# A change to a kernel

A Trainium2 kernel in Tile for eight cores. Each change is traced through the code before it is run; then its result is given, and at the end why.

## The inputs

From the reference program:

~~~python
D_MODEL = 2048
BATCH = 1
SEQ = 1024
DEPTH = 1
D_MIX = D_MODEL
SB_HEADS = 8
SB_HEAD_DIM = 128
SB_WIDTH = SB_HEADS * SB_HEAD_DIM
DF_HEADS = 8
DF_QK_DIM = 64
DF_V_DIM = 2 * DF_QK_DIM
DF_WIDTH = DF_HEADS * DF_V_DIM
ROPE_DIM = DF_QK_DIM // 4
ROPE_THETA = 500000.0
PLE_DIM = 256
Q_BLOCK = 128
NORM_EPS = 1e-6
SUBLN_EPS = 1e-5
LAMBDA_STD = 0.1
IN_SIZES = (SB_WIDTH, SB_WIDTH, SB_WIDTH, SB_WIDTH,
            DF_HEADS * 2 * DF_QK_DIM, DF_HEADS * 2 * DF_QK_DIM,
            DF_WIDTH, DF_WIDTH)
IN_COLS = sum(IN_SIZES)
kernel_name = "hybrid_stickbreak_diffattn_ple"
_drawn_inputs = setup_float32
def setup_float32(seed: int = 0) -> dict:
    key = jax.random.key(0)
    ks = jax.random.split(key, 16)
    f32 = jnp.float32
    nrm = lambda k, shape, scale: jax.random.normal(k, shape, f32) * scale
    return {
        "x": nrm(ks[0], (BATCH, SEQ, D_MODEL), 1.0),
        "p": nrm(ks[1], (DEPTH, BATCH, SEQ, PLE_DIM), 1.0),
        "norm_mix_g": 1.0 + nrm(ks[2], (DEPTH, D_MODEL), 0.02),
        "w_in": nrm(ks[3], (DEPTH, D_MODEL, IN_COLS), D_MODEL ** -0.5),
        "lambda_q1": nrm(ks[4], (DEPTH, DF_QK_DIM), LAMBDA_STD),
        "lambda_k1": nrm(ks[5], (DEPTH, DF_QK_DIM), LAMBDA_STD),
        "lambda_q2": nrm(ks[6], (DEPTH, DF_QK_DIM), LAMBDA_STD),
        "lambda_k2": nrm(ks[7], (DEPTH, DF_QK_DIM), LAMBDA_STD),
        "subln_g": 1.0 + nrm(ks[8], (DEPTH, DF_V_DIM), 0.02),
        "w_out": nrm(ks[9], (DEPTH, D_MIX, D_MODEL), D_MIX ** -0.5),
        "norm_ple_g": 1.0 + nrm(ks[10], (DEPTH, D_MODEL), 0.02),
        "w_ple_gate": nrm(ks[11], (DEPTH, D_MODEL, D_MODEL), D_MODEL ** -0.5),
        "w_ple_proj": nrm(ks[12], (DEPTH, PLE_DIM, D_MODEL), PLE_DIM ** -0.5),
        "norm_final_g": 1.0 + nrm(ks[13], (D_MODEL,), 0.02),
    }
def setup_float32(seed=0):
    import zlib
    import numpy as np
    out = dict(_drawn_inputs(seed))
    spreads = {}
    factors = {'norm_mix_g': 3.93,
     'lambda_k1': 6.312,
     'lambda_q2': 6.707,
     'subln_g': 69.371,
     'norm_ple_g': 200.0,
     'norm_final_g': 21.283,
     'p': 3.172,
     'w_ple_gate': 4.517,
     'w_ple_proj': 3.175}
    for name, (base, spread) in spreads.items():
        noise = np.random.default_rng([zlib.crc32(name.encode()), seed]).standard_normal(out[name].shape)
        drawn = base * np.exp(spread * noise) if base else spread * noise
        out[name] = __import__('jax').numpy.asarray(drawn.astype(out[name].dtype))
    for name, factor in factors.items():
        out[name] = (out[name] * factor).astype(out[name].dtype)
    return out
def setup_inputs():
    return {k: jnp.asarray(v).astype(jnp.bfloat16) for k, v in setup_float32(0).items()}
~~~

## The kernel

This version passes the check below. Parts that the changes do not touch are left out, as marked.

~~~python
import ml_dtypes
import numpy as np
import concourse.bass as bass
from concourse.libnrt import PhysicalAddress, get_dma_mask_from_physical, logical_to_physical_core_id
from concourse import mybir
F32 = mybir.dt.float32
BF16 = mybir.dt.bfloat16
F16 = mybir.dt.float16
AF = mybir.ActivationFunctionType
OP = mybir.AluOpType
AX = mybir.AxisListType
CORES = ("core_a", "core_b", "hbm")
S = 1024
D = 2048
NT = 8
KB = 16
# ... lines 17 to 22 left out
def _chip(arm):
    node = arm.node_id_4
    first = arm.logical - arm.logical % 8
    taken, to = 0, []
    phys = [logical_to_physical_core_id(first + r, node, trn_type="TRN2") for r in range(8)]
    free = {r: get_dma_mask_from_physical(arm.pa.phys, ph) for r, ph in enumerate(phys)}
# ... lines 29 to 33 left out
    for r in range(8):
        to.append((PhysicalAddress.from_phys(phys[r], node_id=node), masks[r]))
# ... lines 36 to 40 left out
def _rope_tables():
    inv = (500000.0 ** (-np.arange(0, 16, 2, dtype=np.float32) / 16.0)).astype(np.float32)
    ang = (np.arange(S, dtype=np.float32)[:, None] * inv[None, :]).astype(np.float32)
    c, s = np.cos(ang).T, np.sin(ang).T
    cos = np.ones((128, S), np.float32)
    sin = np.zeros((128, S), np.float32)
# ... lines 47 to 56 left out
def kernel(tc, ins, outs):
    nc = tc.nc
    x, p, w_in = ins["x"], ins["p"], ins["w_in"]
# ... lines 60 to 62 left out
    cos_d = nc.inline_tensor(cos_np, name="rope_cos")
    sin_d = nc.inline_tensor(sin_np, name="rope_sin")
# ... lines 65 to 67 left out
    tri_d = nc.inline_tensor(tri_np.astype(ml_dtypes.bfloat16), name="tri_tab")
    from contextlib import ExitStack
    with ExitStack() as st:
        big = st.enter_context(tc.tile_pool(name="big", bufs=1))
        con = st.enter_context(tc.tile_pool(name="con", bufs=1))
        tmp = st.enter_context(tc.tile_pool(name="tmp", bufs=2))
        sml = st.enter_context(tc.tile_pool(name="sml", bufs=4))
        psm = st.enter_context(tc.tile_pool(name="psm", bufs=2, space=bass.MemoryType.PSUM))
        K = 1024
        xT = [big.tile([128, S], BF16, name=f"xT{k}", tag=f"xT{k}", offset=k * 2 * K) for k in range(KB)]
        o = 32 * K
        wseg = {}
        for nm in ("sbk", "sbq", "dfk", "dfq", "sbg", "dfg"):
            wseg[nm] = big.tile([128, KB, 128], BF16, name="w" + nm, tag="w" + nm, offset=o)
            o += 4 * K
        wv = big.tile([128, KB, 256], BF16, name="wv", tag="wv", offset=o)
        o = 64 * K
        wo = [None] * KB
        for k in range(8):
            wo[k] = big.tile([128, D], BF16, name=f"wo{k}", tag=f"wo{k}", offset=o)
            o += 4 * K
        od = o
        xr = [big.tile([128, 2, S], BF16, name=f"xr{j}", tag=f"xr{j}", offset=od + (j % 4) * 4 * K) for j in range(8)]
        acc_a = big.tile([128, S], F32, name="acc_a", tag="acc_a", offset=od + 16 * K)
        acc_b = big.tile([128, S], F32, name="acc_b", tag="acc_b", offset=od + 20 * K)
        accb = big.tile([128, S], BF16, name="accb", tag="accb", offset=od + 24 * K)
        aoff = {}
        cur = 128 * K
        def at(nm, shape, dt, nbytes):
            nonlocal cur
            t = big.tile(shape, dt, name=nm, tag=nm, offset=cur)
            aoff[nm] = cur
            cur += nbytes
            return t
        def small(ap, shape, nm, dt=BF16, eng=None):
            t = con.tile(shape, dt, name=nm, tag=nm)
            (eng or nc.sync).dma_start(out=t[:], in_=ap)
            return t
        SEG = dict(sbq=0, sbk=1, sbv=2, sbg=3, dfq=4, dfk=5, dfv=6, dfg=7)
        w_r = w_in[0].rearrange("(kb p) n -> p kb n", p=128)
        def wsl(nm):
            return w_r[:, :, bass.ds(pid * 128 + SEG[nm] * 1024, 128)]
        gm_b = small(ins["norm_mix_g"][0].rearrange("(kb p) -> p kb", p=128), [128, KB], "gm_b", eng=nc.scalar)
        eye_f = small(eye_d[:, :], [128, 128], "eye_f", F32, nc.scalar)
        wst = []
        for j in range(8):
            if j % 2 == 0:
                for nm in ("sbk", "sbq"):
                    nc.sync.dma_start(out=wseg[nm][:, 2 * j:2 * j + 4, :], in_=wsl(nm)[:, 2 * j:2 * j + 4, :])
            nc.sync.dma_start_transpose(out=xr[j][:], in_=x[0, :, j * 256:(j + 1) * 256])
        nc.sync.dma_start(out=wv[:, :, 0:128], in_=wsl("sbv"))
        nc.sync.dma_start(out=wv[:, :, 128:256], in_=wsl("dfv"))
        for nm in ("dfk", "dfq"):
            nc.sync.dma_start(out=wseg[nm][:], in_=wsl(nm))
        cosT = big.tile([128, S], F32, name="cosT", tag="cosT", offset=od)
        sinT = big.tile([128, S], F32, name="sinT", tag="sinT", offset=od + 4 * K)
        wple = big.tile([128, 2, D], BF16, name="wple", tag="wple", offset=od + 24 * K)
        eye_b = con.tile([128, 128], BF16, name="eye_b")
        nc.vector.tensor_copy(eye_b[:], eye_f[:])
        gm = con.tile([128, KB], F32, name="gm")
        nc.vector.tensor_copy(gm[:], gm_b[:])
        ones = con.tile([128, 128], BF16, name="ones")
        nc.vector.memset(ones[:], 1.0)
        rstd = con.tile([128, NT], F32, name="rstd")
        qT = at("qT", [128, S], BF16, 2 * K)
        kT = at("kT", [128, S], BF16, 2 * K)
        sil_s = at("sil_s", [128, S], BF16, 2 * K)
        mix_s = at("mix_s", [128, S], BF16, 2 * K)
        rstd_bc = at("rstd_bc", [128, S], F32, 4 * K)
        qz = [at(f"qz{c}", [128, S], F16, 2 * K) for c in range(2)]
        kd = at("kd", [128, S], F16, 2 * K)
        sil_d = at("sil_d", [128, S], BF16, 2 * K)
        mix_d = at("mix_d", [128, S], BF16, 2 * K)
        v_sb = [at(f"v{t}", [128, 256], BF16, 512) for t in range(NT)]
        mhalf = con.tile([128, 1], F32, name="mhalf")
        nc.vector.memset(mhalf[:], -0.5)
        def rsqrt_pool(dst, ssum, n, eps):
            v = sml.tile([128, 1], F32, name="v", tag="v")
            nc.gpsimd.tensor_scalar(out=v[:], in0=ssum, scalar1=1.0 / n, scalar2=eps, op0=OP.mult, op1=OP.add)
            nc.gpsimd.tensor_tensor(out=dst, in0=v[:], in1=mhalf[:], op=OP.pow)
# ... lines 148 to 195 stand in the diff
            sg = tmp.tile([128, 512], F32, name="sg", tag="gs", bufs=3)
            nc.scalar.activation(sg[:], gs[:], AF.Tanh, scale=0.5)
            nc.gpsimd.tensor_scalar(out=gs[:], in0=gs[:], scalar1=0.5, scalar2=None, op0=OP.mult)
            nc.gpsimd.tensor_tensor(out=sg[:], in0=gs[:], in1=sg[:], op=OP.mult)
            nc.vector.tensor_tensor(out=dst[:, sl], in0=gs[:], in1=sg[:], op=OP.add)
        def proj_v(t):
            ps = psm.tile([128, 256], F32, name="pv", tag="p")
# ... lines 203 to 229 stand in the diff
                c1 = min(W, c0 + 512)
                nc.tensor.matmul(z[:, c0:c1], qT[:, i * 128:(i + 1) * 128], kT[:, c0:c1], start=True, stop=True)
            nb = tmp.tile([128, S], F32, name="nb", tag="f4")
            nc.scalar.activation(nb[:, 0:W], z[:, 0:W], AF.Tanh, scale=-0.5 * SB_SCALE)
            nc.vector.tensor_scalar(out=nb[:, 0:W], in0=nb[:, 0:W], scalar1=0.5, scalar2=0.5, op0=OP.mult, op1=OP.add)
            nc.gpsimd.affine_select(out=nb[:, i * 128:W], in_=nb[:, i * 128:W], pattern=[[-1, 128]],
                                    compare_op=OP.is_gt, fill=1.0, base=0, channel_multiplier=1)
            P = tmp.tile([128, S + 8], F32, name="P", tag="P")
# ... lines 238 to 258 stand in the diff
            nm = sml.tile([128, 2], F32, name="nm", tag="nm")
            for c in range(2):
                s = psm.tile([128, S], F32, name="s", tag="s")
                for c0 in range(0, W, 512):
                    c1 = min(W, c0 + 512)
                    last = c1 == W
# ... lines 265 to 283 stand in the diff
            ss = sml.tile([128, 1], F32, name="ss2", tag="ss")
            jk = tmp.tile([128, 128], F32, name="jk", tag="rb")
# ... lines 286 to 309 stand in the diff
        sub_b = small(ins["subln_g"][0].rearrange("(p o) -> p o", o=1), [128, 1], "sub_b")
        gsub = con.tile([128, 1], F32, name="gsub")
        nc.vector.tensor_scalar(out=gsub[:], in0=sub_b[:], scalar1=1.0 - LAMBDA_INIT, scalar2=None, op0=OP.mult)
        for nm in ("sbg", "dfg"):
# ... lines 314 to 326 stand in the diff
                    me, to = _chip(arm)
                    cc.remote_dma_fused([
                        bass.RemoteDMATransfer(
                            dma_engine_mask=mask, srcs=[src[:, r * 128:(r + 1) * 128]],
# ... lines 331 to 336 stand in the diff
        for c in range(2):
            nc.vector.scalar_tensor_tensor(out=jl[:], in0=lam_t[:, 2 * c, :], scalar=1.0, in1=lam_t[:, 2 * c + 1, :],
                                           op0=OP.mult, op1=OP.mult, accum_out=d12[:, c:c + 1])
# ... lines 340 to 396 stand in the diff
        for cb in range(4):
            cs = slice(cb * 512, (cb + 1) * 512)
            for k in range(8):
                nc.tensor.matmul(acc[cb], rec_d[:, k, :], wo[8 + k][:, cs], start=False, stop=(k == 7))
            nc.vector.tensor_tensor(out=hh[:, cs], in0=acc[cb], in1=xl[:, cs], op=OP.add)
            hg = tmp.tile([128, 512], BF16, name="hg", tag="q0")
            nc.vector.tensor_tensor(out=hg[:], in0=hh[:, cs], in1=gple[:, cs], op=OP.mult)
            jk = tmp.tile([128, 512], F32, name="jk2", tag="gs", bufs=3)
            nc.scalar.activation(jk[:], hh[:, cs], AF.Square, accum_out=ss4[:, cb:cb + 1])
            tp = psm.tile([128, 4, 128], BF16, name="htp", tag="t", bufs=1)
            for j in range(4):
                nc.tensor.transpose(tp[:, j, :], hg[:, j * 128:(j + 1) * 128], eye_b[:])
            nc.scalar.activation(hT[:, cb * 4:(cb + 1) * 4, :], tp[:], AF.Copy)
        sst = con.tile([128, 1], F32, name="sst")
        nc.vector.reduce_sum(out=sst[:], in_=ss4[:], axis=AX.X)
        rple = con.tile([128, 1], F32, name="rple")
        rsqrt_pool(rple[:], sst[:], D, 1e-6)
        nc.gpsimd.tensor_scalar(out=rple[:], in0=rple[:], scalar1=0.5, scalar2=None, op0=OP.mult)
        gfin = big.tile([128, D], BF16, name="gfin", tag="gfin", offset=od)
        nc.sync.dma_start(out=gfin[:], in_=ins["norm_final_g"][:].rearrange("(o d) -> o d", o=1).to_broadcast([128, D]))
        g01 = psm.tile([128, 2, 512], F32, name="g01", tag="s")
        g23 = psm.tile([128, 2, 512], F32, name="g23", tag="s")
        gac = [g01[:, 0, :], g01[:, 1, :], g23[:, 0, :], g23[:, 1, :]]
        h2g = big.tile([128, D], F32, name="h2g", tag="h2g", offset=aoff["rstd_bc"])
        st4 = con.tile([128, 4], F32, name="st4")
        for cb in range(4):
            for k in range(8):
                nc.tensor.matmul(gac[cb], hT[:, k, :], wg[k][:, cb * 512:(cb + 1) * 512], start=(k == 0), stop=False)
        for cb in range(4):
            cs = slice(cb * 512, (cb + 1) * 512)
            for k in range(8, KB):
                nc.tensor.matmul(gac[cb], hT[:, k, :], wg[k][:, cs], start=False, stop=(k == KB - 1))
            sg = tmp.tile([128, 512], F32, name="sg2", tag="gs", bufs=3)
            nc.scalar.activation(sg[:], gac[cb], AF.Tanh, scale=rple[:])
            nc.vector.scalar_tensor_tensor(out=sg[:], in0=sg[:], scalar=1.0, in1=ple[:, cs], op0=OP.add, op1=OP.mult)
            nc.vector.tensor_tensor(out=hh[:, cs], in0=hh[:, cs], in1=sg[:], op=OP.add)
            jk = tmp.tile([128, 512], F32, name="jk3", tag="gs", bufs=3)
            nc.scalar.activation(jk[:], hh[:, cs], AF.Square, accum_out=st4[:, cb:cb + 1])
            nc.gpsimd.tensor_tensor(out=h2g[:, cs], in0=hh[:, cs], in1=gfin[:, cs], op=OP.mult)
        stt = con.tile([128, 1], F32, name="stt")
        nc.vector.reduce_sum(out=stt[:], in_=st4[:], axis=AX.X)
        rfin = con.tile([128, 1], F32, name="rfin")
        rsqrt_pool(rfin[:], stt[:], D, 1e-6)
# ... lines 440 to 445 stand in the diff
                me = arm.logical % 8
                if me:
                    pa, mask = _to_first(arm)
                    cc.remote_dma(every[:, me, :], res[:], remote_sem=cc.sems[0], pid=pa.pnc, routing_id=pa.rid,
                                  dma_engine_mask=mask)
                else:
                    cc.wait_entry_barrier(synchronizes=[every[:]])
                    n = 0
                    for r in range(1, 8):
                        ph = logical_to_physical_core_id(arm.logical + r, arm.node_id_4, trn_type="TRN2")
                        n += bin(get_dma_mask_from_physical(ph, arm.pa.phys)).count("1")
                    nc.sync.dma_start(out=out[0, 0:128, :], in_=res[:])
                    cc.wait_inc(cc.sems[0], n, acquire=[every[:]])
                    for r in range(1, 8):
                        nc.sync.dma_start(out=out[0, r * 128:(r + 1) * 128, :], in_=every[:, r, :])
~~~

## The check

Each version is built for the chip and then run in the instruction-level simulator with its race detector on. The run must end, and the outputs must be finite and agree with the reference within bounds. A version can fail by a data race, a semaphore race, a deadlock, NaN or inf, wrong values, a read of memory that it has not written, or a refusal by the build. The simulator fills memory that was never written with NaN and refuses most reads of bytes that still belong to an earlier tile. Tile gives a tile its slot at its first write; tiles of one tag take their slots in the order in which the code first writes them, while other ready work may be reordered; a deadlock over slots is found when the kernel is built. The race detector takes semaphore waits and drains, with what follows from them, as order. Queue order serves between TensorE's matmuls and transposes, except in the row-tile case below; on another engine it does not order a compute instruction's write after an earlier compute instruction's read, whatever the distance. It also counts as data races, when nothing orders them, two engines on one PSUM bank and 32-partition quadrant, reads included; two matmuls from different row tiles of one tiling mode into one bank and quadrant; and two Pool instructions in which different Q7 cores both read or both write the same 16 partitions, the cores being counted from each operand's start partition. A wait on an engine's compute instruction covers its earlier compute instructions. Most reads of SBUF or PSUM bytes last written under another tensor's name are refused, padding included.

## Change 1, to the kernel above

~~~diff
--- before.py
+++ after.py
@@ -148,48 +148,58 @@
         def startup():
             kps = psm.tile([128, S], F32, name="kps", tag="s")
             qps = psm.tile([128, S], F32, name="qps", tag="s")
+            sqs = []
             for kb in range(KB):
                 raw = xr[kb // 2][:, kb % 2, :]
                 nc.vector.tensor_scalar(out=xT[kb][:], in0=raw, scalar1=gm[:, kb:kb + 1], scalar2=None, op0=OP.mult)
-                own = kb in (1, 3, 5, 7, 9)
                 if kb < 2:
-                    nc.scalar.activation((acc_b if own else acc_a)[:], raw, AF.Square)
+                    nc.scalar.activation((acc_b if kb else acc_a)[:], raw, AF.Square)
                 else:
-                    sq = tmp.tile([128, S], BF16, name="sq", tag="w2", bufs=3)
+                    sq = tmp.tile([128, S], BF16, name="sq", tag="w2", bufs=4)
                     nc.scalar.activation(sq[:], raw, AF.Square)
-                    if own:
+                    if kb in (3, 5, 7, 9):
                         nc.gpsimd.tensor_tensor(out=acc_b[:], in0=acc_b[:], in1=sq[:], op=OP.add)
+                    elif kb < 12:
+                        nc.vector.tensor_tensor(out=acc_a[:], in0=acc_a[:], in1=sq[:], op=OP.add)
                     else:
-                        dst = accb if kb == KB - 1 else acc_a
-                        nc.vector.tensor_tensor(out=dst[:], in0=acc_a[:], in1=sq[:], op=OP.add)
-                if kb == 12:
-                    nc.vector.tensor_tensor(out=acc_a[:], in0=acc_a[:], in1=acc_b[:], op=OP.add)
+                        sqs.append(sq)
+                if kb == 13:
+                    nc.vector.tensor_tensor(out=accb[:], in0=acc_a[:], in1=acc_b[:], op=OP.add)
+                    sqs.append(accb)
                 for nm, ps in (("sbk", kps), ("sbq", qps)):
                     for h in range(2):
                         sl = slice(h * 512, (h + 1) * 512)
                         nc.tensor.matmul(ps[:, sl], wseg[nm][:, kb, :], xT[kb][:, sl], start=(kb == 0), stop=(kb == KB - 1))
+            fill(1.0)
             rc_ps = psm.tile([128, NT], F32, name="rc_ps", tag="av", bufs=1)
             for t in range(NT):
-                nc.tensor.matmul(rc_ps[:, t:t + 1], accb[:, t * 128:(t + 1) * 128], ones[:, 0:1], start=True, stop=True)
+                for n, sq in enumerate(sqs):
+                    nc.tensor.matmul(rc_ps[:, t:t + 1], sq[:, t * 128:(t + 1) * 128], ones[:, 0:1],
+                                     start=(n == 0), stop=(n == len(sqs) - 1))
+            fill(2.4)
             nc.vector.tensor_scalar(out=rstd[:], in0=rc_ps[:], scalar1=1.0 / D, scalar2=1e-6, op0=OP.mult, op1=OP.add)
             nc.gpsimd.tensor_tensor(out=rstd[:], in0=rstd[:], in1=mhalf[:].to_broadcast([128, NT]), op=OP.pow)
             for h in range(2):
                 sl = slice(h * 512, (h + 1) * 512)
-                rp = psm.tile([128, 512], F32, name="rp", tag="t", bufs=1)
+                rp = psm.tile([128, 512], F32, name="rp", tag="t" if h == 0 else "av", bufs=1)
                 for t in range(4):
                     nc.tensor.matmul(rp[:, t * 128:(t + 1) * 128], rstd[:, h * 4 + t:h * 4 + t + 1].to_broadcast([128, 128]),
                                      eye_f[:], start=True, stop=True)
                 nc.vector.tensor_copy(rstd_bc[:, sl], rp[:])
                 for ps, dst in ((kps, kT), (qps, qT)):
                     nc.vector.tensor_tensor(out=dst[:, sl], in0=ps[:, sl], in1=rstd_bc[:, sl], op=OP.mult)
-        def projT(nm, h):
+                fill(0.5)
+            fill(1.5)
+        later = []
+        def group(nm, h):
             ps = psm.tile([128, 512], F32, name="ps", tag="p")
             for kb in range(KB):
                 nc.tensor.matmul(ps[:], wseg[nm][:, kb, :], xT[kb][:, h * 512:(h + 1) * 512],
                                  start=(kb == 0), stop=(kb == KB - 1))
+                yield 0.263
             return ps
         def proj_gate(nm, h, dst):
-            ps = projT(nm, h)
+            ps = yield from group(nm, h)
             sl = slice(h * 512, (h + 1) * 512)
             gs = tmp.tile([128, 512], F32, name="gs", tag="gs", bufs=3)
             nc.vector.tensor_tensor(out=gs[:], in0=ps[:], in1=rstd_bc[:, sl], op=OP.mult)
@@ -203,27 +213,93 @@
             for kb in range(KB):
                 nc.tensor.matmul(ps[:], xT[kb][:, t * 128:(t + 1) * 128], wv[:, kb, :],
                                  start=(kb == 0), stop=(kb == KB - 1))
+                yield 0.131
             nc.scalar.activation(v_sb[t][:], ps[:], AF.Copy, scale=rstd[:, t:t + 1])
         def proj_rope(nm, h):
-            ps = projT(nm, h)
+            ps = yield from group(nm, h)
             sl = slice(h * 512, (h + 1) * 512)
             q0 = tmp.tile([128, 512], F16, name="q0", tag="q0")
             sc = DF_SCALE if nm == "dfq" else 1.0
             nc.vector.scalar_tensor_tensor(out=q0[:], in0=ps[:], scalar=sc, in1=rstd_bc[:, sl], op0=OP.mult, op1=OP.mult)
-            pr = psm.tile([128, 512], F32, name="pr", tag="p")
-            nc.tensor.matmul(pr[:], rot_b[:], q0[:], start=True, stop=True)
-            a = tmp.tile([128, 512], F32, name="ra", tag="gs", bufs=3)
-            nc.gpsimd.tensor_tensor(out=a[:], in0=q0[:], in1=cosT[:, sl], op=OP.mult)
-            b = tmp.tile([128, 512], F32, name="rbb", tag="gs", bufs=3)
-            nc.vector.tensor_tensor(out=b[:], in0=pr[:], in1=sinT[:, sl], op=OP.mult)
-            if nm == "dfq":
-                for c in range(2):
-                    r = slice(c * 64, c * 64 + 64)
-                    nc.gpsimd.tensor_tensor(out=qz[c][r, sl], in0=a[r, :], in1=b[r, :], op=OP.add)
-            else:
-                nc.gpsimd.tensor_tensor(out=kd[:, sl], in0=a[:], in1=b[:], op=OP.add)
+            def tail():
+                pr = psm.tile([128, 512], F32, name="pr", tag="p")
+                nc.tensor.matmul(pr[:], rot_b[:], q0[:], start=True, stop=True)
+                a = tmp.tile([128, 512], F32, name="ra", tag="gs", bufs=3)
+                nc.gpsimd.tensor_tensor(out=a[:], in0=q0[:], in1=cosT[:, sl], op=OP.mult)
+                b = tmp.tile([128, 512], F32, name="rbb", tag="gs", bufs=3)
+                nc.vector.tensor_tensor(out=b[:], in0=pr[:], in1=sinT[:, sl], op=OP.mult)
+                if nm == "dfq":
+                    for c in range(2):
+                        r = slice(c * 64, c * 64 + 64)
+                        nc.gpsimd.tensor_tensor(out=qz[c][r, sl], in0=a[r, :], in1=b[r, :], op=OP.add)
+                else:
+                    nc.gpsimd.tensor_tensor(out=kd[:, sl], in0=a[:], in1=b[:], op=OP.add)
+            later.append([6, tail])
+        ple = con.tile([128, D], BF16, name="ple")
+        def embed():
+            ptp = psm.tile([128, 2, 128], BF16, name="ptp", tag="t", bufs=1)
+            for k in range(2):
+                nc.tensor.transpose(ptp[:, k, :], p_s[:, k * 128:(k + 1) * 128], eye_b[:])
+            pT = con.tile([128, 2, 128], BF16, name="pT")
+            nc.scalar.activation(pT[:], ptp[:], AF.Copy)
+            def rest():
+                for cb in range(4):
+                    pq = psm.tile([128, 512], F32, name="pq", tag="p")
+                    for k in range(2):
+                        nc.tensor.matmul(pq[:], pT[:, k, :], wple[:, k, cb * 512:(cb + 1) * 512], start=(k == 0), stop=(k == 1))
+                    nc.scalar.activation(ple[:, cb * 512:(cb + 1) * 512], pq[:], AF.Copy, scale=0.5)
+            later.append([10, rest])
+            yield 0.2
+        def out_s(cb):
+            if cb < 2:
+                acc[cb] = psm.tile([128, 512], F32, name=f"acc{cb}", tag="p")[:]
+            elif cb == 2:
+                both = psm.tile([128, 2, 512], F32, name="acc23", tag="s")
+                acc[2], acc[3] = both[:, 0, :], both[:, 1, :]
+            for k in range(8):
+                nc.tensor.matmul(acc[cb], rec_s[:, k, :], wo[k][:, cb * 512:(cb + 1) * 512], start=(k == 0), stop=False)
+                yield 0.263
+        def sb_gate():
+            yield from proj_gate("sbg", 0, sil_s)
+            yield from proj_gate("sbg", 1, sil_s)
+        def df_gate():
+            yield from proj_gate("dfg", 0, sil_d)
+            yield from proj_gate("dfg", 1, sil_d)
+        acc = [None] * 4
+        streams = [(f"v{t}", proj_v(t)) for t in range(4)]
+        streams += [("dfk0", proj_rope("dfk", 0)), ("dfq0", proj_rope("dfq", 0))]
+        streams += [(f"v{t}", proj_v(t)) for t in range(4, 8)]
+        streams += [("dfk1", proj_rope("dfk", 1)), ("dfq1", proj_rope("dfq", 1))]
+        streams += [("sbg", sb_gate()), ("embed", embed()), ("dfg", df_gate())]
+        done = set()
+        sent = []
+        def step():
+            nm, g = streams[0]
+            try:
+                cost = next(g)
+            except StopIteration:
+                streams.pop(0)
+                done.add(nm)
+                return 0.0
+            for e in later:
+                e[0] -= 1
+            while later and later[0][0] <= 0:
+                later.pop(0)[1]()
+            return cost
+        debt = [0.0]
+        def fill(us):
+            debt[0] += us
+            while debt[0] > 0 and streams:
+                debt[0] -= step()
+        def need(*names):
+            for nm in names:
+                while nm not in done:
+                    debt[0] -= step()
+        def flush():
+            while later:
+                later.pop(0)[1]()
         av_all = big.tile([128, S], F32, name="av_all", tag="av_all", offset=od + 12 * K)
-        def sb_tile(i):
+        def sb_a(i):
             W = (i + 1) * 128
             z = psm.tile([128, S], F32, name="z", tag="s")
             for c0 in range(0, W, 512):
@@ -238,21 +314,29 @@
             nc.vector.memset(P[:, W:W + 1], 1.0)
             nc.vector.tensor_tensor_scan(out=P[:, 0:W][:, ::-1], data0=nb[:, 0:W][:, ::-1],
                                          data1=zero[:, 0:1].to_broadcast([128, W]), initial=1.0, op0=OP.mult, op1=OP.add)
-            w = tmp.tile([128, S], BF16, name="w", tag="w2", bufs=3)
+            w = tmp.tile([128, S], BF16, name="w", tag="w2", bufs=4)
             (nc.gpsimd if i % 2 else nc.vector).tensor_tensor(out=w[:, 0:W], in0=P[:, 1:W + 1], in1=P[:, 0:W], op=OP.subtract)
+            yield
             tp = psm.tile([128, S], BF16, name="tp", tag="t", bufs=1)
             for j in range(i + 1):
                 nc.tensor.transpose(tp[:, j * 128:(j + 1) * 128], w[:, j * 128:(j + 1) * 128], eye_b[:])
-            wT = tmp.tile([128, S], BF16, name="wT", tag="w2", bufs=3)
+            wT = tmp.tile([128, S], BF16, name="wT", tag="w2", bufs=4)
             nc.scalar.activation(wT[:, 0:W], tp[:, 0:W], AF.Copy)
+            need(f"v{i}")
+            yield
             av = psm.tile([128, 128], F32, name="av", tag="av", bufs=1)
             for j in range(i + 1):
                 nc.tensor.matmul(av[:], v_sb[j][:, 0:128], wT[:, j * 128:(j + 1) * 128], start=(j == 0), stop=(j == i))
             nc.vector.tensor_copy(av_all[:, i * 128:(i + 1) * 128], av[:])
+            yield
         def sb_finish(i):
             sl = slice(i * 128, (i + 1) * 128)
             nc.gpsimd.tensor_tensor(out=mix_s[:, sl], in0=av_all[:, sl], in1=sil_s[:, sl], op=OP.mult)
-        def df_tile(i):
+        def df_a(i):
+            need("dfk0", "dfq0", *(("dfk1", "dfq1") if i > 3 else ()))
+            fill(1.6)
+            if later:
+                flush()
             W = (i + 1) * 128
             pp = tmp.tile([128, 2, S], BF16, name="pp", tag="f4")
             sm = sml.tile([128, 2], F32, name="sm", tag="sm")
@@ -265,19 +349,24 @@
                     nc.tensor.matmul(s[:, c0:c1], qz[c][:, i * 128:(i + 1) * 128], kd[:, c0:c1], start=True, stop=not last)
                     if last:
                         nc.tensor.matmul(s[:, i * 128:W], eye_b[:], tri_b[:], start=False, stop=True)
+                if c == 0:
+                    fill(0.5)
                 nc.vector.tensor_reduce(out=nm[:, c:c + 1], in_=s[:, 0:W], axis=AX.X, op=OP.max, negate=True)
                 nc.scalar.activation(pp[:, c, 0:W], s[:, 0:W], AF.Exp, bias=nm[:, c:c + 1], accum_out=sm[:, c:c + 1])
             rc = sml.tile([128, 2], F32, name="rc", tag="rc")
             nc.vector.reciprocal(rc[:], sm[:])
             rr = sml.tile([128, 1], F32, name="rr", tag="rr")
             nc.vector.scalar_tensor_tensor(out=rr[:], in0=sm[:, 0:1], scalar=nlam[:, 0:1], in1=rc[:, 1:2], op0=OP.mult, op1=OP.mult)
-            a = tmp.tile([128, S], BF16, name="a", tag="w2", bufs=3)
+            a = tmp.tile([128, S], BF16, name="a", tag="w2", bufs=4)
             nc.vector.scalar_tensor_tensor(out=a[:, 0:W], in0=pp[:, 1, 0:W], scalar=rr[:, 0:1], in1=pp[:, 0, 0:W], op0=OP.mult, op1=OP.add)
+            yield
             tp = psm.tile([128, S], BF16, name="tp", tag="t", bufs=1)
             for j in range(i + 1):
                 nc.tensor.transpose(tp[:, j * 128:(j + 1) * 128], a[:, j * 128:(j + 1) * 128], eye_b[:])
-            aT = tmp.tile([128, S], BF16, name="aT", tag="w2", bufs=3)
+            aT = tmp.tile([128, S], BF16, name="aT", tag="w2", bufs=4)
             nc.scalar.activation(aT[:, 0:W], tp[:, 0:W], AF.Copy)
+            need(f"v{i}")
+            yield
             av = psm.tile([128, 128], F32, name="av", tag="av", bufs=1)
             for j in range(i + 1):
                 nc.tensor.matmul(av[:], aT[:, j * 128:(j + 1) * 128], v_sb[j][:, 128:256], start=(j == 0), stop=(j == i))
@@ -286,24 +375,21 @@
             nc.scalar.activation(jk[:], av[:], AF.Square, scale=rc[:, 0:1], accum_out=ss[:])
             r2 = sml.tile([128, 1], F32, name="r2", tag="r2")
             rsqrt_pool(r2[:], ss[:], 128, 1e-5)
-            on = tmp.tile([128, 128], BF16, name="on", tag="on", bufs=8)
-            df_on[i] = on
-            nc.vector.tensor_scalar(out=on[:], in0=av[:], scalar1=rc[:, 0:1], scalar2=r2[:], op0=OP.mult, op1=OP.mult)
+            nc.vector.tensor_scalar(out=mix_d[:, i * 128:(i + 1) * 128], in0=av[:], scalar1=rc[:, 0:1], scalar2=r2[:], op0=OP.mult, op1=OP.mult)
+            yield
         def df_finish(i):
             tq = psm.tile([128, 128], BF16, name="tq", tag="av", bufs=1)
-            on = df_on[i]
-            nc.tensor.transpose(tq[:], on[:], eye_b[:])
             sl = slice(i * 128, (i + 1) * 128)
+            nc.tensor.transpose(tq[:], mix_d[:, sl], eye_b[:])
             nc.vector.scalar_tensor_tensor(out=mix_d[:, sl], in0=tq[:], scalar=gsub[:, 0:1], in1=sil_d[:, sl], op0=OP.mult, op1=OP.mult)
         zero = con.tile([128, 1], F32, name="zero")
         nc.gpsimd.memset(zero[:], 0.0)
         for c in range(2):
             nc.gpsimd.memset(qz[c][:], 0.0)
-        startup()
+        rec_s = con.tile([128, 8, 128], BF16, name="rec_s")
+        rec_d = con.tile([128, 8, 128], BF16, name="rec_d")
         rot_b = small(rot_d[:, :], [128, 128], "rot_b", F16)
         tri_b = small(tri_d[:, :], [128, 128], "tri_b")
-        nc.sync.dma_start(out=cosT[:], in_=cos_d[:, :])
-        nc.sync.dma_start(out=sinT[:], in_=sin_d[:, :])
         lam_t = con.tile([128, 4, 64], BF16, name="lam_t")
         for n, nm in enumerate(("lambda_q1", "lambda_k1", "lambda_q2", "lambda_k2")):
             nc.sync.dma_start(out=lam_t[:, n, :], in_=ins[nm][:, :].to_broadcast([128, 64]))
@@ -314,13 +400,10 @@
             nc.sync.dma_start(out=wseg[nm][:], in_=wsl(nm))
         for k in range(8):
             nc.sync.dma_start(out=wo[k][:], in_=ins["w_out"][0, k * 128:(k + 1) * 128, :])
-        nc.sync.dma_start(out=wple[:], in_=ins["w_ple_proj"][0].rearrange("(kb p) n -> p kb n", p=128))
         xl = con.tile([128, D], BF16, name="xl")
         nc.sync.dma_start(out=xl[:], in_=x[0, bass.ds(pid * 128, 128), :])
         p_s = small(p[0, 0], [128, 256], "p_s")
         gple = small(ins["norm_ple_g"][:, :].to_broadcast([128, D]), [128, D], "gple")
-        rec_s = con.tile([128, 8, 128], BF16, name="rec_s")
-        rec_d = con.tile([128, 8, 128], BF16, name="rec_d")
         def a2a(dst, src):
             with tc.collective(replica_groups=GROUPS, shared_outs=[dst[:]], sems=1) as cc:
                 for arm in tc.SwitchCoreId([mybir.EngineType.Pool], n=256):
@@ -331,6 +414,12 @@
                             dsts=[bass.Dst(dst[:, me, :], rid=pa.rid, pnc=pa.pnc, write_sem=cc.sems[0].sem)])
                         for r, (pa, mask) in enumerate(to)])
                 cc.wait_inc(cc.sems[0], 16, acquire=[dst[:]])
+        manual = tc.manual_schedule(engines={mybir.EngineType.PE})
+        manual.__enter__()
+        startup()
+        nc.sync.dma_start(out=cosT[:], in_=cos_d[:, :])
+        nc.sync.dma_start(out=sinT[:], in_=sin_d[:, :])
+        nc.sync.dma_start(out=wple[:], in_=ins["w_ple_proj"][0].rearrange("(kb p) n -> p kb n", p=128))
         nlam = con.tile([128, 1], F32, name="nlam")
         d12 = con.tile([128, 2], F32, name="d12")
         jl = con.tile([128, 64], F32, name="jl")
@@ -340,57 +429,43 @@
         e12 = con.tile([128, 2], F32, name="e12")
         nc.scalar.activation(e12[:], d12[:], AF.Exp)
         nc.vector.scalar_tensor_tensor(out=nlam[:], in0=e12[:, 1:2], scalar=-LAMBDA_INIT, in1=e12[:, 0:1], op0=OP.add, op1=OP.subtract)
-        df_on = {}
-        for i in range(4):
-            proj_v(i)
-            sb_tile(i)
-        proj_rope("dfk", 0)
-        proj_rope("dfq", 0)
-        for i in range(4):
-            proj_v(i + 4)
-            sb_tile(i + 4)
-            df_tile(i)
-        proj_rope("dfk", 1)
-        proj_rope("dfq", 1)
-        df_tile(4)
-        df_tile(5)
-        proj_gate("sbg", 0, sil_s)
-        proj_gate("sbg", 1, sil_s)
+        seq = [("s", 0), ("s", 1), ("s", 2), ("s", 3), ("d", 0), ("s", 4), ("d", 1), ("s", 5), ("d", 2), ("s", 6),
+               ("d", 3), ("s", 7), ("d", 7), ("d", 6), ("d", 5), ("d", 4)]
+        amount = [3.6] * 4 + [2.0] * 8 + [4.4] * 4 + [2.0] * 2
+        live = []
+        for n in range(len(seq) + 2):
+            f = amount[n]
+            if n < len(seq):
+                kind, i = seq[n]
+                g = (sb_a if kind == "s" else df_a)(i)
+                live.append(g)
+                next(g)
+            fill(f * 0.4)
+            if n >= 2:
+                next(live[n - 2])
+                fill(f * 0.3)
+                next(live[n - 2])
+            fill(f * 0.3)
+            if "sbg" in done and n > 13 and not sent:
+                sent.append(1)
+                for i in range(NT):
+                    sb_finish(i)
+                a2a(rec_s, mix_s)
+                streams.extend((f"o{c}", out_s(c)) for c in range(4))
+        need("dfg")
+        flush()
+        fill(2.2)
         for i in range(NT):
-            sb_finish(i)
-        a2a(rec_s, mix_s)
-        df_tile(6)
-        df_tile(7)
-        for h in range(2):
-            proj_gate("dfg", h, sil_d)
-            for i in range(h * 4, h * 4 + 4):
-                df_finish(i)
+            df_finish(i)
         a2a(rec_d, mix_d)
+        need("o0", "o1", "o2", "o3")
         for k in range(8, 16):
             wo[k] = big.tile([128, D], BF16, name=f"wo{k}", tag=f"wo{k}", offset=od + (k - 8) * 4 * K)
-        order = [8, 9, 10, 11, 12, 13, 14, 15]
-        ptp = psm.tile([128, 2, 128], BF16, name="ptp", tag="t", bufs=1)
-        for k in range(2):
-            nc.tensor.transpose(ptp[:, k, :], p_s[:, k * 128:(k + 1) * 128], eye_b[:])
-        pT = con.tile([128, 2, 128], BF16, name="pT")
-        nc.vector.tensor_copy(pT[:], ptp[:])
-        ple = con.tile([128, D], BF16, name="ple")
-        for cb in range(4):
-            pq = psm.tile([128, 512], F32, name="pq", tag="p")
-            for k in range(2):
-                nc.tensor.matmul(pq[:], pT[:, k, :], wple[:, k, cb * 512:(cb + 1) * 512], start=(k == 0), stop=(k == 1))
-            nc.scalar.activation(ple[:, cb * 512:(cb + 1) * 512], pq[:], AF.Copy, scale=0.5)
-        for k in order:
-            nc.sync.dma_start(out=wo[k][:], in_=ins["w_out"][0, k * 128:(k + 1) * 128, :])
         wg = [big.tile([128, D], BF16, name=f"wg{k}", tag=f"wg{k}", offset=(k * 4 + 32) % 64 * K) for k in range(KB)]
-        for k in range(KB):
-            nc.sync.dma_start(out=wg[k][:], in_=ins["w_ple_gate"][0, k * 128:(k + 1) * 128, :])
-        acc01 = [psm.tile([128, 512], F32, name=f"acc{c}", tag="p") for c in range(2)]
-        acc23 = psm.tile([128, 2, 512], F32, name="acc23", tag="s")
-        acc = [acc01[0][:], acc01[1][:], acc23[:, 0, :], acc23[:, 1, :]]
-        for cb in range(4):
-            for k in range(8):
-                nc.tensor.matmul(acc[cb], rec_s[:, k, :], wo[k][:, cb * 512:(cb + 1) * 512], start=(k == 0), stop=False)
+        for w_, k in [(wo, 12), (wo, 13), (wo, 10), (wg, 0), (wg, 1), (wo, 14), (wo, 15), (wo, 8), (wo, 9), (wg, 2), (wg, 3),
+                      (wg, 6), (wg, 7), (wo, 11), (wg, 4), (wg, 5)] + [(wg, k) for k in range(8, 16)]:
+            src = ins["w_out" if w_ is wo else "w_ple_gate"]
+            nc.sync.dma_start(out=w_[k][:], in_=src[0, k * 128:(k + 1) * 128, :])
         hT = big.tile([128, KB, 128], BF16, name="hT", tag="hT", offset=aoff["kd"])
         hh = big.tile([128, D], F32, name="hh", tag="hh", offset=aoff["qT"])
         ss4 = con.tile([128, 4], F32, name="ss4")
@@ -440,6 +515,7 @@
         res = big.tile([128, D], BF16, name="res", tag="res", offset=aoff["kd"] + 4 * K)
         nc.vector.tensor_scalar(out=res[:, 0:1024], in0=h2g[:, 0:1024], scalar1=rfin[:], scalar2=None, op0=OP.mult)
         nc.scalar.activation(res[:, 1024:2048], h2g[:, 1024:2048], AF.Copy, scale=rfin[:])
+        manual.__exit__(None, None, None)
         every = big.tile([128, 8, D], BF16, name="every", tag="every", offset=64 * K)
         with tc.collective(replica_groups=GROUPS, shared_outs=[every[:]], sems=1) as cc:
             for arm in tc.SwitchCoreId([mybir.EngineType.Pool, mybir.EngineType.SP], n=256):
~~~

### Trace

1. Hunks in order.
- Startup: squares into tag `w2` (now four slots), a list `sqs`, `accb` now written at `kb == 13`, `rc_ps` accumulated from five operands (tag `av`), second `rp` moved from tag `t` to `av`, and `fill(...)` calls between these.
- `projT` becomes the generator `group`; `proj_gate`, `proj_v` and `proj_rope` become generators that yield a cost after each matmul (tag `p`).
- `tail`, `embed`, `rest`, `out_s`, `streams`, `step`, `fill`, `need`, `flush` are new.
- `sb_tile` and `df_tile` become three-stage generators `sb_a` and `df_a`; `w`, `wT`, `a` and `aT` use `w2` with four slots; the tag `on` goes and `mix_d` takes its place.
- `rec_s` and `rec_d` are allocated earlier; `startup()` moves down, and the `cosT`, `sinT` and `wple` loads move down with it; the PE runs under `manual_schedule`.
- The main loop runs over `seq` and `amount`; the weight loads are reordered; the manual section ends after `res`.

2. Squares in startup. `kb` 0 writes `acc_a` and `kb` 1 writes `acc_b`. For 3, 5, 7 and 9 Pool adds into `acc_b`; for 2, 4, 6, 8, 10 and 11 Vector adds into `acc_a`. For 12 to 15, `sqs.append(sq)` keeps the tile. At 13, `accb = acc_a + acc_b` is appended.
So `sqs` is sq12, sq13, accb, sq14, sq15: all sixteen squares are covered once. Is `w2` short of slots? Four kept squares need four slots, and earlier squares are released by their additions. The fifth `w2` tile is first written after startup, when the rc matmuls have been traced. This closes at `bufs=4`.

3. Does `accb` overlap a live buffer? It sits at `od + 24 * K`; the `xr` tiles end at `od + 16 * K`. `wple` shares that offset, and its load follows `startup()`, so `accb` is read before it is overwritten. `cosT` and `sinT` over `xr` are likewise loaded afterwards. Closed by `startup()` standing ahead of the three `dma_start` lines.

4. `rc_ps`, eight columns in one bank. Column t runs five matmuls, `start=(n == 0)`. A start clears the written-bits of the whole bank for the quadrants, as the Trainium skill's PSUM page states, so column 1's start clears column 0's bits. Column 0's group is complete by then, and only bits are cleared, not data. The loop is t outside and n inside, so no two groups are open together. Closed.

5. `fill` within startup. `streams[0]` is `("v0", proj_v(0))`. `proj_v` takes tile `pv` from tag `p`, and each `next` emits one matmul and returns 0.131. `debt` starts at 0.0.
`fill(1.0)`: after seven steps the debt is 1.0 - 0.917 = 0.083, still above 0; after the eighth it is -0.048. v0 has eight of its sixteen matmuls, reading `xT[0..7]` and `wv`, both already written. No harm yet.

6. `fill(2.4)` comes after the rc matmuls and before `nc.vector.tensor_scalar(out=rstd[:], in0=rc_ps[:], ...)`. The debt becomes 2.352. Eight more v0 steps cost 1.048 and leave 1.304. The debt is positive, so `step()` calls `next(g)` once more.
That seventeenth call leaves the `kb` loop and executes `nc.scalar.activation(v_sb[t][:], ps[:], AF.Copy, scale=rstd[:, t:t + 1])` with t = 0. Then `StopIteration` pops v0 and returns 0.0. About ten steps of v1 follow: nine leave 0.125, and the tenth makes it -0.006.

7. Who has written `rstd` by that activation? `rstd = con.tile([128, NT], F32, name="rstd")` only declares it. Its first write in the code is the `tensor_scalar` on the line after `fill(2.4)`, and the `pow` on Pool follows that. Before the change, `proj_v` was first called after `startup()`, so both writes preceded the read. Now the ScalarE read is issued first.

8. Could the scheduler still put the write first? Dependencies are taken from access history in program order: a later write after an earlier read gives a write-after-read edge, which places the write behind the read. The manual schedule names PE only and does not move a ScalarE read after a Vector write. `rstd` also gets its slot at its first write, so at this read it has neither contents nor a slot. `con` uses `bufs=1`, and no other line writes under the name `rstd`. No printed line supplies the bytes, so the read is of memory never written. Whether the builder or the simulator reports it first, the fault is the same read.

9. Does the same happen to v1? Ten of its matmuls are done before `rstd` is written. The remaining six and its activation come with the fills inside the `h` loop, after the `pow`. Only v0 is affected. Do those fills reach the rope stream before `cosT` is loaded? Startup fills sum to 5.9, while v0 to v3 cost 64 × 0.131 = 8.38, so no.

10. Second `rp` on tag `av` with one slot: `rc_ps` was read by the `tensor_scalar` before this tile's first write. Closed.

11. Main loop counts. `len(seq)` is 16 and `amount` has 4 + 8 + 4 + 2 = 18 entries, matching `len(seq) + 2`. Each tile generator has three yields: one `next` at trip n and two at trip n + 2. At n = 2, tile 0 receives its second and third; at n = 17, tile 15 does. No `StopIteration` escapes.

12. Tag `p` slots: an open stream holds one, and a `tail` or `rest` takes the other in turn. `acc0` and `acc1` come after the `dfg` stream, by when ten steps have run `rest`. `acc23` takes one `s` slot; `df_a` can rotate through the other, since each `s` is read before the next is needed. No cycle appears.

13. `sent` needs `sbg` done after n > 13. v plus rope cost 16 × 8 × 0.131 = 16.8 and 4 × 4.2 = 16.8, with 8.4 for `sbg`, about 42 in total; startup fills and the amounts through n = 14 already exceed that. `need("o0", ...)` therefore finds its streams.

14. `df_finish` transposes `mix_d[:, sl]` and then writes the same slice from `tq`; the write depends on the transpose through `tq`. The writer of `mix_d` is the third stage of `df_a`. Closed.

15. Weighing: the slots, counts and ranges examined close. The `rstd` read in step 6 does not: 2.352 of debt exceeds the 1.048 left of v0, so its activation precedes the first write on every run. The forecast is a read of memory never written, met at v0's evacuation.

Verdict before the run: it reads memory that it has not written, or goes out of bounds (chance of passing: 4 in 100).

### Result

The version read memory that it had not written, or went out of bounds.

~~~text
concourse.bass_interp.WorkerFailure: Worker process crashed during simulation: 1 (exit code 1), 2 (exit code 1), 3 (exit code 1), 4 (exit code 1), 5 (exit code 1), 6 (exit code 1), 7 (exit code 1), 8 (exit code 1)
Worker 1 raised RuntimeError: Attempt to read data for sbuf tensor rstd_186 (id: 56) accessed memory that's uninitialized
(The other workers' errors are in this exception's `raised`, and on stderr.)
~~~

## Trying a fix

Steps 6 and 7 already found this fault: `rstd_186` (id: 56), named in worker 1's message, is the tile `rstd`. A repair must put its `tensor_scalar` and `pow` ahead of `fill(2.4)`. No other startup fill reads it early.

~~~diff
--- before.py
+++ after.py
@@ -177,7 +177,7 @@
                     nc.tensor.matmul(rc_ps[:, t:t + 1], sq[:, t * 128:(t + 1) * 128], ones[:, 0:1],
                                      start=(n == 0), stop=(n == len(sqs) - 1))
-            fill(2.4)
             nc.vector.tensor_scalar(out=rstd[:], in0=rc_ps[:], scalar1=1.0 / D, scalar2=1e-6, op0=OP.mult, op1=OP.add)
             nc.gpsimd.tensor_tensor(out=rstd[:], in0=rstd[:], in1=mhalf[:].to_broadcast([128, NT]), op=OP.pow)
+            fill(2.4)
             for h in range(2):
                 sl = slice(h * 512, (h + 1) * 512)
~~~

The activation of v0 now follows both writes of `rstd` in program order, so it waits for `pow`. The TensorE order is unchanged. The fill ends inside v1, so v0 and v1 hold the two `p` slots and no third tile waits before the `rp` matmuls. No buffer is added. The remaining risk is a fault later in the reordered loop or weight loads that the early stop hid; the recounted slots and ranges show none. Chance of passing: 83 in 100.

The patched version passed the check.

The run confirms the cause, and the check finds no second fault in the reordered loop and weight loads; the patched version was not run on a chip. The patch cures the fault, and gives up no part of the change: TensorE keeps its order and every `fill` keeps its amount. `fill(1.0)` still stands above the writes, safe only while its budget ends inside v0. Another place to mend is `proj_v`, whose activation could be deferred until `rstd` is written. So moving the two writes ahead of `fill(2.4)` is one repair and not, as the try's "must" had it, the only one.

## Why change 1 failed

The deciding rule is that a read takes its dependencies from the accesses traced before it, so a write that is traced after it cannot supply it; most reads of never-written bytes are then refused, by the check. Before the change `proj_v` was called only after `startup()`, which had both writes behind it. A chip would be harmed too, by the code: v0's projection would be scaled by whatever lay in `rstd`, and `v_sb[0]` enters every attention tile.

The trace in hindsight. The forecast was right, and by the right cause. Steps 6 and 7 decided it, and a recount of the debt agrees with them. Step 8 left open "Whether the builder or the simulator reports it first"; the worker message shows the simulator did, so the build let it through. Step 12, on tag `p` and `s` slots, is argued without a full trace; the build getting through and the patched version passing with those lines kept settle that doubt. The trace named no second fault, and the patched version showed none.

To carry over. When straight code becomes a generator pumped by a cost budget, count the budget up to each pump point and check that every part of the generator which that budget reaches, the code after the last yield included, reads only operands already written above that point.
